# Ordering of the first weight splits on GpSimd against the last S5 state work in the shared weight region

A Trainium2 kernel in raw Bass, reviewed for correctness before it was run.

## The reference

~~~python
import math
import jax, jax.numpy as jnp
from jax import lax
import numpy as np
D_MODEL = 1024
BATCH = 1
SEQ = 1024
DEPTH = 2
DEC_BATCH = 8
DEC_SEQ = 1
PAST_LEN = 256
PAGE_SIZE = 128
N_A_LAYERS = DEPTH // 2
N_B_LAYERS = DEPTH - N_A_LAYERS
GROUP_SIZE = 16
N_GROUPS = D_MODEL // GROUP_SIZE
STATE_DIM = 64
N_HEADS = 8
HEAD_DIM = D_MODEL // N_HEADS // 2
ROT_DIM = HEAD_DIM // 4
ROPE_THETA = 500000.0
D_FF = ((8 * D_MODEL // 3 + 255) // 256) * 256
Q_BLOCK = 128
EPS = 1e-5
NEG = -1e30
kernel_name = "yoco_s5_diffattn_step"
def rmsnorm(x, g):
    xf = x.astype(jnp.float32)
    r = lax.rsqrt(jnp.mean(xf * xf, axis=-1, keepdims=True) + EPS)
    return (xf * r * g.astype(jnp.float32)).astype(x.dtype)
def rope_partial(x, pos):
    inv = ROPE_THETA ** (-jnp.arange(0, ROT_DIM, 2, dtype=jnp.float32) / ROT_DIM)
    ang = pos.astype(jnp.float32)[:, None] * inv[None, :]
    cos = jnp.cos(ang)[None, :, None, None, :]
    sin = jnp.sin(ang)[None, :, None, None, :]
    xf = x.astype(jnp.float32)
    half = ROT_DIM // 2
    x1, x2, xp = xf[..., :half], xf[..., half:ROT_DIM], xf[..., ROT_DIM:]
    out = jnp.concatenate([x1 * cos - x2 * sin, x2 * cos + x1 * sin, xp], axis=-1)
    return out.astype(x.dtype)
def swiglu(h, wg, wu, wd):
    return (jax.nn.silu(h @ wg) * (h @ wu)) @ wd
def s5_mixer(u, h0_re, h0_im, a_re, a_im, log_dt, b_re, b_im, c_re, c_im, d, w_ga, w_gb):
    bsz, seqlen, _ = u.shape
    f32 = jnp.float32
    a_re = a_re.astype(f32); a_im = a_im.astype(f32)
    dt = jnp.exp(log_dt.astype(f32))[:, None]
    mag = jnp.exp(dt * a_re)
    ang = dt * a_im
    abar_re = mag * jnp.cos(ang)
    abar_im = mag * jnp.sin(ang)
    den = a_re * a_re + a_im * a_im
    nr = abar_re - 1.0
    ni = abar_im
    f_re = (nr * a_re + ni * a_im) / den
    f_im = (ni * a_re - nr * a_im) / den
    b_re = b_re.astype(f32); b_im = b_im.astype(f32)
    bbar_re = f_re[..., None] * b_re - f_im[..., None] * b_im
    bbar_im = f_re[..., None] * b_im + f_im[..., None] * b_re
    ug = u.astype(f32).reshape(bsz, seqlen, N_GROUPS, GROUP_SIZE)
    bu_re = jnp.einsum("blgh,gph->blgp", ug, bbar_re)
    bu_im = jnp.einsum("blgh,gph->blgp", ug, bbar_im)
    ar = jnp.broadcast_to(abar_re, bu_re.shape)
    ai = jnp.broadcast_to(abar_im, bu_re.shape)
    def combine(e1, e2):
        ar1, ai1, br1, bi1 = e1
        ar2, ai2, br2, bi2 = e2
        return (ar2 * ar1 - ai2 * ai1,
                ar2 * ai1 + ai2 * ar1,
                ar2 * br1 - ai2 * bi1 + br2,
                ar2 * bi1 + ai2 * br1 + bi2)
    acum_re, acum_im, hs_re, hs_im = lax.associative_scan(combine, (ar, ai, bu_re, bu_im), axis=1)
    h0r = h0_re.astype(f32)[:, None]
    h0i = h0_im.astype(f32)[:, None]
    h_re = hs_re + acum_re * h0r - acum_im * h0i
    h_im = hs_im + acum_re * h0i + acum_im * h0r
    y = (jnp.einsum("blgp,ghp->blgh", h_re, c_re.astype(f32))
         - jnp.einsum("blgp,ghp->blgh", h_im, c_im.astype(f32)))
    y = y.reshape(bsz, seqlen, D_MODEL) + d.astype(f32) * u.astype(f32)
    z = jax.nn.gelu(y).astype(u.dtype)
    out = (z @ w_ga) * jax.nn.sigmoid(z @ w_gb)
    return out, h_re[:, -1].astype(h0_re.dtype), h_im[:, -1].astype(h0_im.dtype)
def diff_attention(q, k, v, q_pos, k_pos, lam):
    s = jnp.einsum("bqhcd,bkhcd->bhcqk", q, k, preferred_element_type=jnp.float32) * (HEAD_DIM ** -0.5)
    mask = k_pos[None, :] <= q_pos[:, None]
    s = jnp.where(mask, s, NEG)
    p = jax.nn.softmax(s, axis=-1)
    w = p[:, :, 0] - lam * p[:, :, 1]
    return jnp.einsum("bhqk,bkhe->bqhe", w.astype(v.dtype), v)
def trunk(x, pos, h0_re, h0_im, attend, p):
    bsz, seqlen, _ = x.shape
    new_re, new_im = [], []
    k = v = None
    for layer in range(DEPTH):
        h = rmsnorm(x, p["mix_norm"][layer])
        if layer < N_A_LAYERS:
            i = layer
            y, hr, hi = s5_mixer(h, h0_re[i], h0_im[i], p["ssm_a_re"][i], p["ssm_a_im"][i],
                                 p["ssm_log_dt"][i], p["ssm_b_re"][i], p["ssm_b_im"][i],
                                 p["ssm_c_re"][i], p["ssm_c_im"][i], p["ssm_d"][i],
                                 p["glu_w_a"][i], p["glu_w_b"][i])
            new_re.append(hr)
            new_im.append(hi)
        else:
            j = layer - N_A_LAYERS
            if k is None:
                kv_in = rmsnorm(x, p["kv_norm"])
                k = rope_partial((kv_in @ p["w_k"]).reshape(bsz, seqlen, N_HEADS, 2, HEAD_DIM), pos)
                v = (kv_in @ p["w_v"]).reshape(bsz, seqlen, N_HEADS, 2 * HEAD_DIM)
            q = rope_partial((h @ p["w_q"][j]).reshape(bsz, seqlen, N_HEADS, 2, HEAD_DIM), pos)
            lam_init = 0.8 - 0.6 * math.exp(-0.3 * layer)
            lam = (jnp.exp(jnp.sum(p["lambda_q1"][j].astype(jnp.float32) * p["lambda_k1"][j].astype(jnp.float32)))
                   - jnp.exp(jnp.sum(p["lambda_q2"][j].astype(jnp.float32) * p["lambda_k2"][j].astype(jnp.float32)))
                   + lam_init)
            o = attend(q, k, v, pos, lam)
            o = rmsnorm(o, p["subln"][j]) * (1.0 - lam_init)
            y = o.reshape(bsz, seqlen, D_MODEL) @ p["w_o"][j]
        x = x + y
        x = x + swiglu(rmsnorm(x, p["ffn_norm"][layer]), p["ffn_w_gate"][layer],
                       p["ffn_w_up"][layer], p["ffn_w_down"][layer])
    return rmsnorm(x, p["final_norm"]), k, v, jnp.stack(new_re), jnp.stack(new_im)
def setup_inputs(seed: int = 0) -> dict:
    key = jax.random.key(seed)
    ks = jax.random.split(key, 40)
    nrm = jax.random.normal
    n_pages = PAST_LEN // PAGE_SIZE
    n_used = DEC_BATCH * n_pages
    n_phys = n_used + max(1, n_used // 4)
    hd2 = N_HEADS * 2 * HEAD_DIM
    inp = {}
    inp["x_prompt"] = nrm(ks[0], (BATCH, SEQ, D_MODEL), jnp.float32)
    inp["x_sample"] = nrm(ks[1], (DEC_BATCH, DEC_SEQ, D_MODEL), jnp.float32)
    inp["cache_k"] = nrm(ks[2], (n_phys, PAGE_SIZE, N_HEADS, 2, HEAD_DIM), jnp.float32)
    inp["cache_v"] = nrm(ks[3], (n_phys, PAGE_SIZE, N_HEADS, 2 * HEAD_DIM), jnp.float32)
    inp["state_ssm_re"] = 0.1 * nrm(ks[4], (N_A_LAYERS, DEC_BATCH, N_GROUPS, STATE_DIM), jnp.float32)
    inp["state_ssm_im"] = 0.1 * nrm(ks[5], (N_A_LAYERS, DEC_BATCH, N_GROUPS, STATE_DIM), jnp.float32)
    inp["page_table"] = jax.random.permutation(ks[6], n_phys)[:n_used].reshape(DEC_BATCH, n_pages).astype(jnp.int32)
    inp["mix_norm"] = 1.0 + 0.01 * nrm(ks[7], (DEPTH, D_MODEL), jnp.float32)
    inp["ffn_norm"] = 1.0 + 0.01 * nrm(ks[8], (DEPTH, D_MODEL), jnp.float32)
    inp["kv_norm"] = 1.0 + 0.01 * nrm(ks[9], (D_MODEL,), jnp.float32)
    inp["final_norm"] = 1.0 + 0.01 * nrm(ks[10], (D_MODEL,), jnp.float32)
    inp["ssm_a_re"] = -0.5 + 0.01 * nrm(ks[11], (N_A_LAYERS, N_GROUPS, STATE_DIM), jnp.float32)
    inp["ssm_a_im"] = (math.pi * jnp.arange(STATE_DIM, dtype=jnp.float32)[None, None, :]
                       + 0.01 * nrm(ks[12], (N_A_LAYERS, N_GROUPS, STATE_DIM), jnp.float32))
    inp["ssm_log_dt"] = jax.random.uniform(ks[13], (N_A_LAYERS, N_GROUPS), jnp.float32,
                                           math.log(0.001), math.log(0.1))
    inp["ssm_b_re"] = nrm(ks[14], (N_A_LAYERS, N_GROUPS, STATE_DIM, GROUP_SIZE), jnp.float32) * (2 * GROUP_SIZE) ** -0.5
    inp["ssm_b_im"] = nrm(ks[15], (N_A_LAYERS, N_GROUPS, STATE_DIM, GROUP_SIZE), jnp.float32) * (2 * GROUP_SIZE) ** -0.5
    inp["ssm_c_re"] = nrm(ks[16], (N_A_LAYERS, N_GROUPS, GROUP_SIZE, STATE_DIM), jnp.float32) * STATE_DIM ** -0.5
    inp["ssm_c_im"] = nrm(ks[17], (N_A_LAYERS, N_GROUPS, GROUP_SIZE, STATE_DIM), jnp.float32) * STATE_DIM ** -0.5
    inp["ssm_d"] = nrm(ks[18], (N_A_LAYERS, D_MODEL), jnp.float32)
    inp["glu_w_a"] = nrm(ks[19], (N_A_LAYERS, D_MODEL, D_MODEL), jnp.float32) * D_MODEL ** -0.5
    inp["glu_w_b"] = nrm(ks[20], (N_A_LAYERS, D_MODEL, D_MODEL), jnp.float32) * D_MODEL ** -0.5
    inp["w_q"] = nrm(ks[21], (N_B_LAYERS, D_MODEL, hd2), jnp.float32) * D_MODEL ** -0.5
    inp["w_k"] = nrm(ks[22], (D_MODEL, hd2), jnp.float32) * D_MODEL ** -0.5
    inp["w_v"] = nrm(ks[23], (D_MODEL, hd2), jnp.float32) * D_MODEL ** -0.5
    inp["lambda_q1"] = 0.1 * nrm(ks[24], (N_B_LAYERS, HEAD_DIM), jnp.float32)
    inp["lambda_k1"] = 0.1 * nrm(ks[25], (N_B_LAYERS, HEAD_DIM), jnp.float32)
    inp["lambda_q2"] = 0.1 * nrm(ks[26], (N_B_LAYERS, HEAD_DIM), jnp.float32)
    inp["lambda_k2"] = 0.1 * nrm(ks[27], (N_B_LAYERS, HEAD_DIM), jnp.float32)
    inp["subln"] = 1.0 + 0.01 * nrm(ks[28], (N_B_LAYERS, 2 * HEAD_DIM), jnp.float32)
    inp["w_o"] = nrm(ks[29], (N_B_LAYERS, hd2, D_MODEL), jnp.float32) * hd2 ** -0.5
    inp["ffn_w_gate"] = nrm(ks[30], (DEPTH, D_MODEL, D_FF), jnp.float32) * D_MODEL ** -0.5
    inp["ffn_w_up"] = nrm(ks[31], (DEPTH, D_MODEL, D_FF), jnp.float32) * D_MODEL ** -0.5
    inp["ffn_w_down"] = nrm(ks[32], (DEPTH, D_FF, D_MODEL), jnp.float32) * D_FF ** -0.5
    return inp
def reference(x_prompt, x_sample, cache_k, cache_v, state_ssm_re, state_ssm_im, page_table,
              mix_norm, ffn_norm, kv_norm, final_norm,
              ssm_a_re, ssm_a_im, ssm_log_dt, ssm_b_re, ssm_b_im, ssm_c_re, ssm_c_im, ssm_d,
              glu_w_a, glu_w_b, w_q, w_k, w_v, lambda_q1, lambda_k1, lambda_q2, lambda_k2,
              subln, w_o, ffn_w_gate, ffn_w_up, ffn_w_down):
    p = dict(mix_norm=mix_norm, ffn_norm=ffn_norm, kv_norm=kv_norm, final_norm=final_norm,
             ssm_a_re=ssm_a_re, ssm_a_im=ssm_a_im, ssm_log_dt=ssm_log_dt,
             ssm_b_re=ssm_b_re, ssm_b_im=ssm_b_im, ssm_c_re=ssm_c_re, ssm_c_im=ssm_c_im, ssm_d=ssm_d,
             glu_w_a=glu_w_a, glu_w_b=glu_w_b, w_q=w_q, w_k=w_k, w_v=w_v,
             lambda_q1=lambda_q1, lambda_k1=lambda_k1, lambda_q2=lambda_q2, lambda_k2=lambda_k2,
             subln=subln, w_o=w_o, ffn_w_gate=ffn_w_gate, ffn_w_up=ffn_w_up, ffn_w_down=ffn_w_down)
    def attend_prompt(q, k, v, pos, lam):
        bsz, seqlen = q.shape[0], q.shape[1]
        nb = seqlen // Q_BLOCK
        qb = jnp.moveaxis(q.reshape(bsz, nb, Q_BLOCK, N_HEADS, 2, HEAD_DIM), 1, 0)
        pb = pos.reshape(nb, Q_BLOCK)
        ob = lax.map(lambda a: diff_attention(a[0], k, v, a[1], pos, lam), (qb, pb))
        return jnp.moveaxis(ob, 0, 1).reshape(bsz, seqlen, N_HEADS, 2 * HEAD_DIM)
    pos_p = jnp.arange(SEQ, dtype=jnp.int32)
    h0_p = jnp.zeros((N_A_LAYERS, x_prompt.shape[0], N_GROUPS, STATE_DIM), state_ssm_re.dtype)
    y_prompt, k_prompt, v_prompt, ssm_re_prompt, ssm_im_prompt = trunk(
        x_prompt, pos_p, h0_p, h0_p, attend_prompt, p)
    dec_b = x_sample.shape[0]
    n_pages = page_table.shape[1]
    past_len = n_pages * PAGE_SIZE
    past_k = cache_k[page_table].reshape(dec_b, past_len, N_HEADS, 2, HEAD_DIM)
    past_v = cache_v[page_table].reshape(dec_b, past_len, N_HEADS, 2 * HEAD_DIM)
    def attend_sample(q, k, v, pos, lam):
        k_all = jnp.concatenate([past_k.astype(k.dtype), k], axis=1)
        v_all = jnp.concatenate([past_v.astype(v.dtype), v], axis=1)
        k_pos = jnp.arange(past_len + q.shape[1], dtype=jnp.int32)
        return diff_attention(q, k_all, v_all, pos, k_pos, lam)
    pos_s = PAST_LEN + jnp.arange(DEC_SEQ, dtype=jnp.int32)
    y_sample, k_sample, v_sample, ssm_re_sample, ssm_im_sample = trunk(
        x_sample, pos_s, state_ssm_re, state_ssm_im, attend_sample, p)
    return (y_prompt, y_sample, k_prompt, v_prompt, ssm_re_prompt, ssm_im_prompt,
            k_sample, v_sample, ssm_re_sample, ssm_im_sample)
_drawn_inputs = setup_inputs
def setup_inputs(seed=0):
    import zlib
    import numpy as np
    out = dict(_drawn_inputs(seed))
    spreads = {}
    factors = {'mix_norm': 5.482,
     'ffn_norm': 5.882,
     'kv_norm': 21.031,
     'final_norm': 33.244,
     'ssm_a_re': 16.05,
     'lambda_q1': 5.705,
     'lambda_k1': 8.0,
     'subln': 64.0,
     'lambda_k2': 2.887}
    for name, (base, spread) in spreads.items():
        noise = np.random.default_rng([zlib.crc32(name.encode()), seed]).standard_normal(out[name].shape)
        drawn = base * np.exp(spread * noise) if base else spread * noise
        out[name] = __import__('jax').numpy.asarray(drawn.astype(out[name].dtype))
    for name, factor in factors.items():
        out[name] = (out[name] * factor).astype(out[name].dtype)
    return out
~~~

## The kernel before

This version failed with a data race:

~~~text
RaceCondition: Single-core race (core 0)
WRITE(w_hi_51) without proper synchronization with prior op READ(H1_118) which is DVE instruction #318, but this WRITE is only synchronized with DVE instructions through #317.
Prior Instruction I-3477 : DVE TensorCopy wait:S[s5_h]>=8 out=[dt.float32@fin_144_set+24:[[64, 128], [1, 8]]] in=[dt.float32@H1_118_set+136:[[2192, 128], [137, 8]]] 
Current Instruction I-928 :  PL TensorCopy wait:S[w_in0]>=16 out=[dt.float32r@w_hi_51_set:[[4096, 128], [1, 1024]]] in=[dt.float32@w_raw_50_set:[[4096, 128], [1, 1024]]]  update:S[w_hi_done]++1
~~~

Parts that the change does not touch are left out, as marked.

~~~python
import math
from contextlib import ExitStack
import numpy as np
import concourse.bass as bass
from concourse import mybir
F32 = mybir.dt.float32
F32R = mybir.dt.float32r
BF16 = mybir.dt.bfloat16
I32 = mybir.dt.int32
ALU = mybir.AluOpType
ACT = mybir.ActivationFunctionType
AXX = mybir.AxisListType.X
ds = bass.ds
P = 128
DM = 1024
KT = DM // P
SEQ = 1024
NS = 8
T = SEQ + NS
NC = 3
CW = T // NC
TB = CW // 4
DFF = 2816
FT = DFF // P
NIT = FT // 2
NH = 8
HC = 16
HD = 64
ROT = 16
EPS = 1e-5
PAGE = 128
NPG = 2
NG = 64
ST = 64
L = 8
NB = SEQ // L
PAIRS = NG // 2
PARTS = 4
PP = PAIRS // PARTS
GP = NG // PARTS
KQ = KT // PARTS
NW = 9
NJ, NI = 16, 8
NN = NW + NJ + NI
BW = NS + NB
HW_ = NS + 1 + NB
UW = 2 * NS + NB
XCH = 8
LAM_INIT = 0.8 - 0.6 * math.exp(-0.3)
TWO_PI = 2.0 * math.pi
MAGIC = 12582912.0
# ... lines 52 to 55 left out
SIN_SCALE = 6.283185
PI_SCALE = 3.1415925
HALF_PI = 1.57079625
N_UNITS = 2 * KT + 2 * (3 * FT) + 3 * KT + KT
SEG1 = 108
U_GLU, U_FFN0 = 0, 2 * KT
U_KVQ = U_FFN0 + 3 * FT
U_O = U_KVQ + 3 * KT
U_FFN1 = U_O + KT
GL0, DN0, OP0 = 3, 8, 6
def build(nc, d):
    ctx = ExitStack()
    with ctx:
# ... lines 69 to 80 left out
        def sem(name):
            return ctx.enter_context(nc.semaphore(name))
        X_AT = top[0]
        X = place("X", [P, KT, T], F32)
        RAW_AT = top[0]
# ... lines 86 to 116 left out
        ACT_AT = top[0]
        act_hi = place("act_hi", [P, KT, T], F32R)
        act_lo = place("act_lo", [P, KT, T], F32R)
        HID_AT = top[0]
        hid_hi = place("hid_hi", [P, 2, 2, T], F32R)
        hid_lo = place("hid_lo", [P, 2, 2, T], F32R)
        MISC_AT = top[0]
        END = nc.sbuf_usable_end
# ... lines 125 to 128 left out
        R = place("R", [P, T], F32, misc)
        gate = place("gate", [P, NC, CW], F32, misc)
        Z = nc.alloc_sbuf_tensor_at("Z", [P, KT, T], F32, offset=HID_AT)
        Y = nc.alloc_sbuf_tensor_at("Y", [P, KT, T], F32, offset=ACT_AT)
# ... lines 133 to 157 left out
        H = [place(f"H{i}", [P, 2, PP, HW_], F32, x) for i, x in ((0, ra), (1, rw))]
# ... lines 159 to 162 left out
        RT = place("RT", [P, PP, 2, P], F32, rb)
# ... lines 164 to 169 left out
        TM = place("TM", [P, PP, 2, P], F32, rb)
# ... lines 171 to 204 left out
        O = nc.alloc_sbuf_tensor_at("O", [P, NH, KT, P], F32, offset=HID_AT)
# ... lines 206 to 220 left out
        pair = [ctx.enter_context(nc.psum_tensor(f"pair{i}", [P, 1024], F32)) for i in range(4)]
# ... lines 222 to 241 left out
        s5_t, s5_rt, s5_k, s5_kc = (sem(x) for x in ("s5_t", "s5_rt", "s5_k", "s5_kc"))
        s5_v, s5_vs, s5_vsc, s5_h, s5_fin = (sem(x) for x in ("s5_v", "s5_vs", "s5_vsc", "s5_h", "s5_fin"))
        s5_y, s5_gelu = sem("s5_y"), sem("s5_gelu")
        s5_ti = sem("s5_ti")
# ... lines 246 to 267 left out
        op_ready, op_added = sem("op_ready"), sem("op_added")
        d_wp, d_row, d_ot = sem("d_wp"), sem("d_row"), sem("d_ot")
        q_zero, on_r, on_p = sem("q_zero"), sem("on_r"), sem("on_p")
        d_sc, d_hi, d_lo = sem("d_sc"), sem("d_hi"), sem("d_lo")
        passed = sem("passed")
        y_done, y_out = sem("y_done"), sem("y_out")
        block = ctx.enter_context(nc.Block())
        n_const = [0, 0]
        slots = [(tt % 4, tt in (0, 1, 2 * KT, 2 * KT + 1)) for tt in range(3 * KT)]
        n_out = [16 * sum(1 for s, r in slots if s == x and not r) for x in range(4)]
        def bc(ap, axis, shape):
            return ap.unsqueeze(axis).to_broadcast(shape)
        def cs(n):
            return slice(n * CW, (n + 1) * CW)
        def settle(eng):
            eng.sem_inc(passed, 1)
        class Chain:
            def __init__(self, eng, own, base=0, settle=False):
                self.eng, self.own, self.base, self.n, self.settle = eng, own, base, 0, settle
            def add(self, ins):
                self.n += 1
                ins.then_inc(self.own, 1)
            def sync(self):
                self.eng.wait_ge(self.own, self.base + self.n)
                if self.settle:
                    settle(self.eng)
            def step(self, ins):
                self.add(ins)
                self.sync()
        def attention_steps(eng, step):
            for c in range(3):
                step(c, 0, c)
            with eng.Fori(0, 3) as t:
                for c in range(3, 19):
                    step(t * 16 + c, t * 2 + c // 8, c)
            for c in range(51, 64):
                step(c, c // 8, c)
        @block.sync
        def _(sp):
            def const(dst, src, late=1):
                n_const[late] += 16
                sp.dma_start(dst, src).then_inc(const_in if late else const0_in, 16)
            const(a_in[:], d["s_abc"], 0)
            const(nvec[:], d["c_nvec"], 0)
            for dst, src in ((b_in, "s_b"), (gb, "s_gb"), (c_in, "s_c")):
                sp.dma_start(dst[:], d[src]).then_inc(b_loaded, 16)
            for j in range(XCH):
                g0 = (j % 2) * (GP // 2)
                sp.dma_start(ublk[j // 2][:, g0:g0 + GP // 2, :], d["x_b"][:, j * (GP // 2):(j + 1) * (GP // 2), :]
                             ).then_inc(xb_in[j], 16)
                if j == 0:
                    const(blk1[:], d["c_blk"])
                    const(ident[:], d["c_ident"])
                    const(negid[:], d["c_negid"])
                    const(d32[:], d["s_d"])
                    const(delta[:], d["c_delta"])
                    const(h0[:], d["s_h0"])
            const(ones[:], d["c_ones"])
            const(gains[:], d["gains"])
            const(identb[:], d["c_identb"])
            const(maskb[:], d["c_maskb"])
            for j in range(4):
                const(lamv[:, j, :], d["lam"][j:j + 1, :].to_broadcast([P, HD]))
            const(gsub[:], d["subln"])
            const(sel[:], d["c_sel"])
            const(pairsel[:], d["c_pairsel"])
            const(evenodd[:], d["c_evenodd"])
            const(eye8[:], d["c_eye8"])
            const(ptab[:], d["page_table"])
            z_v = d["z"].rearrange("(q g h) t -> q h g t", q=PARTS, g=GP)
            z_k = d["z"].rearrange("(k p) t -> p k t", p=P)
            def store_z(q, g0, g1, done):
                sp.wait_ge(s5_gelu, done)
                for s in range(L):
                    sp.dma_start(z_v[q, :, g0:g1, s * NB:(s + 1) * NB], zblk[16 * s:16 * s + 16, g0:g1, NS:BW]
                                 ).then_inc(z_out, 16)
                sp.dma_start(z_v[q, :, g0:g1, SEQ:T], zblk[0:16, g0:g1, 0:NS]).then_inc(z_out, 16)
            sp.wait_ge(s5_zero, 1)
            for q in range(PARTS):
                sp.wait_ge(s5_kc, 2 * q + 2)
                if q:
                    sp.wait_ge(s5_y, 8 * q)
                for n in range(L):
                    for g2 in range(2):
                        sp.dma_start(TM[16 * n:16 * n + 16, :, g2, (L - 1 - n) * 16:P],
                                     Kc[16 * g2:16 * g2 + 16, :, 0:(n + 1) * 16]).then_inc(t_in, 16)
                if q == PARTS - 1:
                    sp.wait_ge(t_in, 256 * PARTS)
                    sp.wait_ge(s5_sb, PARTS)
                    sp.wait_ge(s5_h, 2 * (PARTS - 1))
                    for r in range(4):
                        sp.dma_start(w_raw[:, r, :], d["w"][r]).then_inc(w_in[r], 16)
                    sp.wait_ge(z_out, 144 * (PARTS - 1))
                    sp.wait_ge(s5_vs, PARTS)
                    sp.dma_start(Z[:, 0:2], z_k[:, 0:2]).then_inc(z_in[0], 16)
                    sp.wait_ge(s5_fin, 1)
                    sp.dma_start(Z[:, 2:6], z_k[:, 2:6]).then_inc(z_in[1], 16)
                    sp.dma_start(d["ssm_p"], fin[:]).then_inc(ssm_out, 16)
                    sp.dma_start(d["ssm_s"], hs[:]).then_inc(ssm_out, 16)
                if q < PARTS - 1:
                    store_z(q, 0, GP, 8 * q + 8)
                else:
                    store_z(q, 0, GP // 2, 8 * q + 4)
                    store_z(q, GP // 2, GP, 8 * q + 8)
            for x in range(2):
                sp.wait_ge(z_out, 144 * (PARTS + x))
                sp.dma_start(Z[:, 6 + x:7 + x], z_k[:, 6 + x:7 + x]).then_inc(z_in[2], 16)
            for n in range(NC):
                sp.dma_start(X[:, :, cs(n)], d["x_t"].rearrange("(k p) t -> p k t", p=P)[:, :, cs(n)]
                             ).then_inc(x_in[n], 16)
            def load_units(first, last):
                with sp.Fori(0, (last - first) // 4) as b:
                    for r in range(4):
                        sp.wait_ge(w_split, b * 4 + (first + r - 3))
                        sp.dma_start(w_raw[:, r, :],
                                     d["w"][ds(b * 4 + (first + r), 1)].rearrange("o p n -> (o p) n")
                                     ).then_inc(w_in[r], 16)
            load_units(4, SEG1)
            for x in range(4):
                sp.wait_ge(kv_out[x], n_out[x])
            sp.wait_ge(rope_out, 64)
            sp.wait_ge(kv_evicted, 6 * 3 * KT // 2)
            sp.wait_ge(w_split, SEG1)
            k_v = d["kt"].rearrange("m (h c j) t -> h c m j t", h=NH, c=2)
            q_v = d["qt"].rearrange("m (h c j) t -> h c m j t", h=NH, c=2)
            def load_head(h, par):
                for c in range(2):
                    rows = slice(64 * c, 64 * c + 64)
                    for dst, src in ((kh[rows, par, :], k_v), (qz[rows, par, c, :], q_v)):
                        sp.dma_start(dst,
                                     src[ds(h, 1), c, :, :, 0:SEQ].rearrange("o m j t -> (o m) j t")
                                     ).then_inc(hd_in[par], 16)
                sp.dma_start(vT[:, par, :], d["vt"][ds(h, 1), :, 0:SEQ].rearrange("o e t -> (o e) t")
                             ).then_inc(hd_in[par], 16)
            def load_keys(b, par):
                sp.wait_ge(d_red, b * 2 + 1)
                sp.dma_start(qb[:, par, :], d["qrow"][ds(b, 1), :].to_broadcast([P, DM])
                             ).then_inc(kpg_in[0], 16)
                for j in range(NPG):
                    page = sp.value_load(ptab[0:1, ds(b * 2 + j, 1)], min_val=0, max_val=d["n_pages"] - 1)
                    sp.dma_start(kpg[:, j, :], d["cache_k"][ds(page, 1)].rearrange("o p n -> (o p) n")
                                 ).then_inc(kpg_in[j], 16)
            for par in range(2):
                load_head(par, par)
            sp.wait_ge(d_qrow, 1)
            sp.dma_start(d["qrow"], qrow[:].rearrange("b c m j -> b (c m j)")).then_inc(d_qout, 16)
            sp.wait_ge(d_qout, 16)
            with sp.Fori(0, NH // 2 - 1) as hh:
                for par in range(2):
                    load_keys(hh * 2 + par, par)
                    sp.wait_ge(a_o, hh * 16 + (8 * par + 8))
                    load_head(hh * 2 + (par + 2), par)
            for par in range(2):
                load_keys(NS - 2 + par, par)
            sp.wait_ge(d_red, 2 * NS + 1)
            def load_values(b, par):
                for j in range(NPG):
                    page = sp.value_load(ptab[0:1, ds(b * 2 + j, 1)], min_val=0, max_val=d["n_pages"] - 1)
                    sp.dma_start(vpg[:, 2 * par + j, :], d["cache_v"][ds(page, 1)].rearrange("o p n -> (o p) n")
                                 ).then_inc(vpg_in[2 * par + j], 16)
            def load_unit(u):
                sp.dma_start(w_raw[:, u % 4, :], d["w"][u]).then_inc(w_in[u % 4], 16)
            for par in range(2):
                load_values(par, par)
            sp.wait_ge(a_vt, NH)
            load_unit(SEG1)
            load_unit(SEG1 + 1)
            for b in range(2, NS):
                sp.wait_ge(d_o, b - 1)
                load_values(b, b % 2)
            sp.wait_ge(d_o, NS)
            load_unit(SEG1 + 2)
            load_unit(SEG1 + 3)
            load_units(SEG1 + 4, N_UNITS)
            for n in range(NC):
                sp.wait_ge(y_done, 8 * n + 8)
                sp.dma_start(d["y_t"].rearrange("(k p) t -> p k t", p=P)[:, :, cs(n)], Y[:, :, cs(n)]
                             ).then_inc(y_out, 16)
            sp.wait_ge(y_out, 16 * NC)
            sp.wait_ge(ssm_out, 32)
        @block.gpsimd
        def _(pool):
            g = nc.gpsimd
            def split(u, r, q, first):
                pool.wait_ge(w_in[r], q * 16 + 16)
                if not first:
                    pool.wait_ge(w_used, u - 2)
                    settle(pool)
                g.tensor_copy(w_hi[:, r, :], w_raw[:, r, :]).then_inc(w_hi_done, 1)
                pool.wait_ge(w_hi_done, u + 1)
                settle(pool)
                g.tensor_tensor(w_lo[:, r, :], w_raw[:, r, :], w_hi[:, r, :].bitcast(F32), ALU.subtract
                                ).then_inc(w_split, 1)
            def split_units(first, last):
                with pool.Fori(first // 4, last // 4) as b:
                    for r in range(4):
                        split(b * 4 + r, r, b, False)
            g.memset(bpad[:], 0.0).then_inc(s5_pad, 1)
            g.memset(dI[:], 0.0).then_inc(s5_pad, 1)
            g.memset(TM[:], 0.0).then_inc(s5_zero, 1)
            pool.wait_ge(s5_h, 2 * PARTS)
            pool.wait_ge(s5_y, 8 * PARTS)
            pool.wait_ge(s5_k, 2 * PARTS)
            for r in range(4):
                split(r, r, 0, True)
            split_units(4, SEG1)
            pool.wait_ge(kv_ready, 9 * KT // 2)
            pool.wait_ge(w_split, SEG1)
            g.memset(qz[64:P, :, 0, :], 0.0).then_inc(q_zero, 1)
            pool.wait_ge(q_zero, 1)
            g.memset(qz[0:64, :, 1, :], 0.0).then_inc(q_zero, 1)
            pool.wait_ge(q_zero, 2)
            with pool.Fori(0, NS // 2) as bb:
                for par in range(2):
                    for j in range(NPG):
                        if j == 0:
                            pool.wait_ge(kpg_in[0], bb * 64 + (32 * par + 32))
                        else:
                            pool.wait_ge(kpg_in[1], bb * 32 + (16 * par + 16))
                        settle(pool)
                        g.tensor_tensor(kpg[:, j, :], kpg[:, j, :], qb[:, par, :], ALU.mult).then_inc(d_mul, 1)
            pool.wait_ge(on_r, 1)
            for h in range(6):
                g.tensor_tensor(O[:, h], O[:, h], bc(orst[:, 8 * h:8 * h + 8], 2, [P, KT, P]), ALU.mult
                                ).then_inc(on_p, 1)
            split_units(SEG1, N_UNITS)
        @block.scalar
        def _(act):
            a = nc.scalar
            def square(v, i, k, n):
                if v or i >= 3:
                    act.wait_ge(nm_add, i + (24 * v - 2))
                a.activation(sq[:, n if v == 1 else i % 3, :], X[:, k, cs(n)], ACT.Square).then_inc(nm_sq, 1)
            def root(v, n):
                act.wait_ge(nm_ss, 3 * v + n + 1)
                a.activation(std[0:TB, n, :], bank[7][0:TB, 4 * n:4 * n + 4], ACT.Sqrt,
                             scale=1.0 / DM, bias=eps_t[0:TB, :]).then_inc(nm_std, 1)
            def row(v, n):
                act.wait_ge(nm_bc, 3 * v + n + 1)
                a.activation(R[:, cs(n)], bank[6][:, 0:CW], ACT.Copy).then_inc(nm_r, 1)
            def high(w, first, last):
                for i in range(first, last):
                    n, k = i // KT, i % KT
                    act.wait_ge(at_tmp, 24 * w + i + 1)
                    a.activation(act_hi[:, k, cs(n)], tmp[:, i % 4, :], ACT.Copy).then_inc(at_hi, 1)
            def norm_after(v, w, chunk):
                chunk(0)
                root(v, 0)
                chunk(1)
                row(v, 0)
                high(w, 0, 4)
                root(v, 1)
                high(w, 4, 8)
                chunk(2)
                row(v, 1)
                high(w, 8, 16)
                root(v, 2)
                row(v, 2)
                high(w, 16, 24)
            act.wait_ge(const0_in, n_const[0])
            a.activation(sm[:, 0, :], a_in[:, 2, :], ACT.Exp).then_inc(s5_act, 1)
            act.wait_ge(s5_small, 1)
            a.activation(decay[:], decay[:], ACT.Exp).then_inc(s5_act, 1)
            act.wait_ge(s5_small, 2)
            a.activation(sinT[:, :, 0:NW], sinT[:, :, 0:NW], ACT.Sin, scale=SIN_SCALE)
            a.activation(cosT[:], cosT[:], ACT.Sin, scale=SIN_SCALE).then_inc(s5_act, 1)
            for j in range(XCH):
                g0 = (j % 2) * (GP // 2)
                act.wait_ge(xb_in[j], 16)
                if j == 0:
                    act.wait_ge(s5_small, 3)
                if j >= 2:
                    act.wait_ge(nb_ss, j - 1)
                a.activation(sqb[:, j % 2], ublk[j // 2][:, g0:g0 + GP // 2, :], ACT.Square).then_inc(nb_sq, 1)
            act.wait_ge(nb_ss, XCH)
            a.activation(stdb[:], bank[6][:, 0:UW], ACT.Sqrt, scale=1.0 / DM, bias=eps_t[:]).then_inc(nb_std, 1)
            def tables(q):
                CB, SB = CBs[q % 2], SBs[q % 2]
                flat = [x[:].rearrange("p a i j -> p (a i j)") for x in (CB, SB, CBt)]
                act.wait_ge(s5_sum, q + 1)
                if q:
                    act.wait_ge(s5_sb, q)
                a.activation(flat[1], flat[0], ACT.Sin, scale=PI_SCALE).then_inc(s5_sin, 1)
                a.activation(flat[2], flat[0], ACT.Sin, scale=HALF_PI).then_inc(s5_sin, 1)
                act.wait_ge(s5_sin, 2 * q + 2)
                a.activation(flat[2], flat[2], ACT.Square).then_inc(s5_sq, 1)
                a.activation(flat[0], flat[1], ACT.Square).then_inc(s5_sq, 1)
                act.wait_ge(s5_sq, 2 * q + 2)
                a.activation(flat[2], flat[2], ACT.Identity, scale=-2.0, bias=one_t[:])
                a.activation(flat[0], flat[0], ACT.Identity, scale=-2.0, bias=one_t[:]).then_inc(s5_cb, 1)
            def padded(q):
                act.wait_ge(s5_bb, q + 1)
                if q == 0:
                    act.wait_ge(s5_pad, 1)
                if q >= 2:
                    act.wait_ge(s5_k, 2 * (q - 1))
                for g2 in range(2):
                    rows = slice(64 * g2, 64 * g2 + 64)
                    last = a.activation(bpad[rows, q % 2, :, :, g2, :], bbar[rows, q % 2, 0:2], ACT.Copy)
                last.then_inc(s5_bp, 1)
            def turned(q):
                if q:
                    act.wait_ge(s5_vs, q)
                for r in range(4):
                    act.wait_ge(s5_t, 4 * q + r + 1)
                    a.activation(RT[:, 2 * r:2 * r + 2, :, :].rearrange("p a c n -> p (a c n)"),
                                 bank[4 + r], ACT.Copy).then_inc(s5_rt, 1)
            def samples(q):
                act.wait_ge(s5_vs, q + 1)
                if q >= 2:
                    act.wait_ge(s5_h, 2 * (q - 1))
                a.activation(vsb[:, q % 2].rearrange("p a x b -> p (a x b)"), bank[7][:, 0:2 * PP * NS], ACT.Copy
                             ).then_inc(s5_vsc, 1)
            def kernel_out(q):
                if q:
                    act.wait_ge(t_in, 256 * q)
                for r in range(2):
                    act.wait_ge(s5_k, 2 * q + r + 1)
                    a.activation(Kc[:, 4 * r:4 * r + 4, :].rearrange("p a n -> p (a n)"), bank[4 + r][0:32, :], ACT.Copy
                                 ).then_inc(s5_kc, 1)
            def gelu(q, first, last):
                if q and not first:
                    act.wait_ge(z_out, 144 * q)
                for r in range(first, last):
                    act.wait_ge(s5_y, 8 * q + r + 1)
                    a.activation(zblk[:].rearrange("p (a y) n -> p a y n", y=2)[:, 2 * (r // 2):2 * (r // 2) + 2, r % 2, :],
                                 bank[4 + r % 4][:, 0:2 * BW].rearrange("p (a n) -> p a n", a=2),
                                 ACT.Gelu_apprx_tanh).then_inc(s5_gelu, 1)
            padded(0)
            tables(0)
            turned(0)
            samples(0)
            kernel_out(0)
            tables(1)
            def z_high(k):
                act.wait_ge(z_in[0 if k < 2 else 1 if k < 6 else 2], 32 if k == 7 else 16)
                a.activation(act_hi[:, k, 0:SEQ].rearrange("p (b s) -> p b s", s=L),
                             Z[:, k, 0:SEQ].rearrange("p (s b) -> p b s", s=L), ACT.Copy)
                a.activation(act_hi[:, k, SEQ:T], Z[:, k, SEQ:T], ACT.Copy).then_inc(z_hi, 1)
            for q in range(PARTS):
                if q + 1 < PARTS:
                    padded(q + 1)
                    turned(q + 1)
                    samples(q + 1)
                gelu(q, 0, 4)
                if q == PARTS - 1:
                    act.wait_ge(s5_fin, 1)
                    z_high(0)
                    z_high(1)
                gelu(q, 4, 8)
                if q + 1 < PARTS:
                    kernel_out(q + 1)
                if q + 2 < PARTS:
                    tables(q + 2)
            for k in range(2, KT):
                z_high(k)
            def glu(m, n):
                act.wait_ge(gl_ready, m * 3 + (n + 1))
                a.activation(gate[:, n, :], bank[2 * n + 1][:, 0:CW], ACT.Sigmoid).then_inc(gl_sig, 1)
                act.wait_ge(gl_done, m * 3 + (GL0 + n + 1))
                act.wait_ge(nm_add, m * 3 + (24 + n - 2))
                settle(act)
                a.activation(sq[:, n, :], X[:, ds(m, 1), cs(n)].rearrange("p o t -> p (o t)"), ACT.Square
                             ).then_inc(nm_sq, 1)
            with act.Fori(0, KT - 1) as m:
                for n in range(NC):
                    glu(m, n)
            def ffn_gate(f, tile, base):
                t = tile % 2
                par = (tile // 2) % 2
                for n in range(NC):
                    i = base + (3 * tile + n)
                    act.wait_ge(gu_ready, i + 1)
                    a.activation(gate[:, n, :], bank[2 * n][:, 0:CW], ACT.Silu).then_inc(gu_silu, 1)
                    act.wait_ge(hid_tmp, i + 1)
                    a.activation(hid_hi[:, par, t, cs(n)], tmp[:, n, :], ACT.Copy).then_inc(hid_hi_s, 1)
            def ffn(f):
                for t in range(2):
                    ffn_gate(f, t, 66 * f)
                with act.Fori(0, (NIT - 1) // 2) as b:
                    for t in range(4):
                        ffn_gate(f, t + 2, b * 12 + 66 * f)
            def norm_after_down(f, v, w):
                for q in range(24):
                    act.wait_ge(dn_added, DN0 + 240 + 264 * f + q + 1)
                    square(v, q, q % 8, q // 8)
                    if q == 12:
                        root(v, 0)
                    if q == 15:
                        row(v, 0)
                    if q == 20:
                        root(v, 1)
                    if q >= 16 and w:
                        high(w, q - 16, q - 15)
                row(v, 1)
                if w:
                    high(w, 8, 16)
                root(v, 2)
                row(v, 2)
                if w:
                    high(w, 16, 24)
# ... lines 669 to 777 left out
        def _(dve):
# ... lines 779 to 912 left out
            def angles(q):
                pr = slice(q * PP, q * PP + PP)
                if q >= 2:
                    dve.wait_ge(s5_h, 2 * (q - 1))
                tt(CBs[q % 2][:], bc(sinT[:, pr, NW + NJ:NN], 3, S4), bc(sinT[:, pr, NW:NW + NJ], 2, S4), ALU.add
                   ).then_inc(s5_sum, 1)
            def sines(q):
                SB = SBs[q % 2]
# ... lines 921 to 957 left out
            def states(q):
                pr, Hq = slice(q * PP, q * PP + PP), H[q % 2]
                CB, SB = CBs[q % 2], SBs[q % 2]
# ... lines 961 to 969 left out
                for m in range(2):
                    dve.wait_ge(s5_v, 2 * q + m + 1)
                    if q or m:
                        dve.wait_ge(s5_h, 2 * q + m)
                    am = slice(4 * m, 4 * m + 4)
                    cb, sb_ = (x[:, am].rearrange("p a i j -> p (a i j)") for x in (CB, SB))
# ... lines 976 to 997 left out
                    c.add(tt(h_r, h_r, tw[:, 0], ALU.subtract))
                    tt(h_i, h_i, tw[:, 1], ALU.add).then_inc(s5_h, 1)
                dve.wait_ge(s5_h, 2 * q + 2)
                for x in range(2):
                    last = v_.tensor_copy(fin[:, x, pr, :], Hq[:, x, :, HW_ - 1:HW_])
                if q == PARTS - 1:
                    last.then_inc(s5_fin, 1)
            def inputs(q):
                tt(ublk[q][:], ublk[q][:], bc(Rb[:], 1, [P, GP, UW]), ALU.mult).then_inc(u_done, 1)
# ... lines 1007 to 1237 left out
        def _(pe):
# ... lines 1239 to 1342 left out
            def outputs_s5(q):
# ... lines 1344 to 1347 left out
                for it in range(4):
                    pe.wait_ge(s5_h, 2 * q + it // 2 + 1)
                    if it >= 2:
                        pe.wait_ge(s5_gelu, 8 * q + 2 * it - 2)
# ... lines 1352 to 1578 left out
def constants():
# ... lines 1580 to 1586 left out
    return {
        "c_nvec": np.tile(nvec, (P, 1)),
# ... lines 1589 to 1592 left out
        "c_delta": np.tile(np.eye(16, dtype=f), (2, 1)),
# ... lines 1594 to 1598 left out
        "c_eye8": np.tile(np.eye(NS, dtype=f).reshape(1, 64), (P, 1)),
# ... lines 1600 to 1621 left out
def kernel(x_prompt, x_sample, cache_k, cache_v, state_ssm_re, state_ssm_im, page_table,
# ... lines 1623 to 1669 left out
    for name, a in arrays.items():
        feed[name] = np.ascontiguousarray(a)
        d[name] = nc.dram_tensor(name, a.shape, mybir.dt.from_np(a.dtype), kind="ExternalInput").ap()
    for name, shape in outs.items():
        d[name] = nc.dram_tensor(name, shape, F32, kind="ExternalOutput").ap()
    for name, shape in scratch.items():
        d[name] = nc.dram_tensor(name, shape, F32, kind="Internal").ap()
# ... lines 1677 to 1687 left out
~~~

## The change

The weight buffers share SBUF with S5 scratch such as `H1`, so GpSimd must not write its first `w_hi` and `w_lo` slots until the S5 phase has finished with that memory. The change makes GpSimd wait on `s5_fin`, which the Vector engine raises with its last copy of the final states out of `H1`. It replaces the wait on the eighth `s5_h`, which comes before those copies. The waits on `s5_y` and `s5_k` stay and cover the TensorE readers.

~~~diff
--- before.py
+++ after.py
@@ -464,9 +464,9 @@
                         split(b * 4 + r, r, b, False)
             g.memset(bpad[:], 0.0).then_inc(s5_pad, 1)
             g.memset(dI[:], 0.0).then_inc(s5_pad, 1)
             g.memset(TM[:], 0.0).then_inc(s5_zero, 1)
-            pool.wait_ge(s5_h, 2 * PARTS)
+            pool.wait_ge(s5_fin, 1)
             pool.wait_ge(s5_y, 8 * PARTS)
             pool.wait_ge(s5_k, 2 * PARTS)
             for r in range(4):
                 split(r, r, 0, True)
~~~

## The check

The check is the build for the chip, then a run in the instruction-level simulator with its race detector on. The run must end, and the outputs must be finite and agree with the reference within bounds. The ways it can end:

A. it passes
B. a data race: two accesses to the same memory (SBUF, PSUM or DRAM) that nothing orders, a PSUM bank conflict among them
C. a semaphore race: a wait that different increments can meet, or an increment or clear that is not ordered with a wait and can change what the wait sees
D. deadlock or hang: instructions wait on each other for ever, whether the build finds the cycle, the simulator stops, or the run times out
E. NaN or inf turns up in an output or on the way
F. wrong values: finite, but they differ from the reference by more than the check allows
G. a read of memory that was never written or still holds another tile's data, or an access out of bounds
H. the build refuses the kernel: no space, an operand or instruction that the hardware rules do not allow, or a check of the builder such as low-precision accumulation
I. the chip stops the program with an error

## The review, before the run

**The reported pair.** The earlier reader is `v_.tensor_copy(fin[:, x, pr, :], Hq[:, x, :, HW_ - 1:HW_])`. `HW_` is 8 + 1 + 128 = 137, so source offset 136 with stride 137 is the `x = 0` copy, Vector instruction #318. For q = 3 the destination offset is 3·8 = 24, which also matches `fin+24`. Instruction #317 is the last `tt(h_i, ...).then_inc(s5_h, 1)`, which is all that `s5_h >= 8` proves.

The `x = 1` copy is #319. `last` points at it, and `last.then_inc(s5_fin, 1)` runs only when `q == PARTS - 1`. The VectorE queue is strict FIFO and the increment fires on completion. `s5_fin >= 1` therefore covers #318 and #319, which closes the reported pair.

**What dropping `s5_h` could lose.** Nothing. The copies follow `dve.wait_ge(s5_h, 2 * q + 2)`, which is 8 at q = 3. The new wait therefore implies the old one, along with every earlier Vector access to scratch.

**Semaphore counts.**
- `s5_fin` has one visible increment, and SP, ACT and now GpSimd wait for 1. No visible line clears it.
- `s5_y` is 8 per quarter, so 32. `s5_k` is 2 per quarter, so 8. Both waits are unchanged.

**Deadlock.** GpSimd issues its three memsets before the wait. `states(3)` depends on TensorE, ACT and earlier Vector work, and no visible wait there needs `w_split` or `w_hi_done`. SP issues the four `w_raw` loads before its own `s5_fin` wait. No cycle appears.

**Other readers under `w_hi` and `w_lo`.**
- TensorE reads of `H1` and other operands end with `s5_y >= 32`.
- `Kc` and the `t_in` transfers are covered through `w_in[0]`, because SP waits `t_in >= 256 * PARTS` before loading `w_raw`.
- ACT's `padded(3)` comes before the TensorE work behind `s5_k`.
- ACT's last `gelu` calls and the `zblk` stores are not covered by the GpSimd waits. This is safe only if `zblk` lies outside the weight region. The same holds for `fin` and `hs`. Those placements are not shown.

**Weight ring.** Unit u loads into `w_raw` slot r after `w_split >= u - 3`, so unit u-4 has been fully split. `split` waits `w_used >= u - 2` before reusing `w_hi[:, r]` and takes `w_hi_done >= u + 1` before reading it back. `SEG1` = 108 and `N_UNITS` = 180 are both multiples of 4, so the slots line up.

**Least trusted place.** This is the tail of the last quarter, which the earlier run did not reach. Both halves of `store_z` for q = 3 are issued before `sp.wait_ge(z_out, 144 * (PARTS + x))`. At x = 0 the wait is for 576 while up to 720 can arrive. `z_in[2]` likewise carries two loads, with waits at 16 and 32.

The Trainium skill's page "DMA: Bandwidth & Descriptors" warns that two DMAs in flight on one semaphore make a partial count ambiguous. For the weight ring the code keeps one semaphore per slot. In its favour, the two halves are separated by four more gelus and two `z_high` calls, so the first half should land first in simulated time. A strict checker could still object.

**ACT writing `act_hi[:, 0:2]` early.** `z_high(0)` starts after `gelu(3, 0, 4)` and `s5_fin`, while TensorE may still be on `it = 3`. That overlap began before GpSimd's first split, and the earlier report named only the `H1` pair.

**Numerics, shapes and space.** The diff changes no operand, shape or placement. The hi/lo split is untouched: `w_lo` is `w_raw` minus the rounded `w_hi`. No new uninitialised read arises. The later phases cannot be confirmed from the failed run or fully from the visible lines.

Chances: A 0.65, B 0.14, C 0.07, D 0.03, E 0.02, F 0.05, G 0.02, H 0.01, I 0.01.

Forecast: A

## The result

The version failed with a semaphore race.

~~~text
SemaphoreRace: SP (I-345) waits for semaphore $167 z_out >= 576, which can be met by SP (I-325) (incremented it to 448), SP (I-326) (incremented it to 464), SP (I-327) (incremented it to 480), SP (I-328) (incremented it to 496), SP (I-329) (incremented it to 512), SP (I-330) (incremented it to 528), SP (I-331) (incremented it to 544), SP (I-332) (incremented it to 560), SP (I-333) (incremented it to 576) and also by SP (I-335) (incremented it to 592), SP (I-336) (incremented it to 608), SP (I-337) (incremented it to 624), SP (I-338) (incremented it to 640), SP (I-339) (incremented it to 656), SP (I-340) (incremented it to 672), SP (I-341) (incremented it to 688), SP (I-342) (incremented it to 704), SP (I-343) (incremented it to 720): on hardware the wait may pass after either.
~~~

## The repair

A later version passed the same check. Against the failing version:

~~~diff
--- before.py
+++ after.py
@@ -237,19 +237,20 @@
         s5_small = sem("s5_small")
         s5_zero = sem("s5_zero")
         s5_w, s5_g = sem("s5_w"), sem("s5_g")
         s5_sum, s5_sin, s5_sq, s5_cb, s5_sb = (sem(x) for x in ("s5_sum", "s5_sin", "s5_sq", "s5_cb", "s5_sb"))
         s5_bb, s5_bp = sem("s5_bb"), sem("s5_bp")
         s5_t, s5_rt, s5_k, s5_kc = (sem(x) for x in ("s5_t", "s5_rt", "s5_k", "s5_kc"))
         s5_v, s5_vs, s5_vsc, s5_h, s5_fin = (sem(x) for x in ("s5_v", "s5_vs", "s5_vsc", "s5_h", "s5_fin"))
         s5_y, s5_gelu = sem("s5_y"), sem("s5_gelu")
         s5_ti = sem("s5_ti")
-        z_in = [sem(f"z_in{i}") for i in range(3)]
+        z_in = [sem(f"z_in{i}") for i in range(4)]
+        z_last = [sem(f"z_last{i}") for i in range(2)]
         t_in, z_out, ssm_out = (sem(x) for x in ("t_in", "z_out", "ssm_out"))
         z_hi, z_lo = sem("z_hi"), sem("z_lo")
         gl_ready, gl_sig, gl_mul, gl_done = (sem(x) for x in ("gl_ready", "gl_sig", "gl_mul", "gl_done"))
         gu_ready, gu_silu, hid_tmp, hid_hi_s, hid_lo_s = (
             sem(x) for x in ("gu_ready", "gu_silu", "hid_tmp", "hid_hi_s", "hid_lo_s"))
         dn_ready, dn_added = sem("dn_ready"), sem("dn_added")
         kv_ready, kv_evicted, kv_roped = sem("kv_ready"), sem("kv_evicted"), sem("kv_roped")
         kv_out = [sem(f"kv_out{i}") for i in range(4)]
         rope_in, rope_out = sem("rope_in"), sem("rope_out")
@@ -330,24 +331,24 @@
                 const(lamv[:, j, :], d["lam"][j:j + 1, :].to_broadcast([P, HD]))
             const(gsub[:], d["subln"])
             const(sel[:], d["c_sel"])
             const(pairsel[:], d["c_pairsel"])
             const(evenodd[:], d["c_evenodd"])
             const(eye8[:], d["c_eye8"])
             const(ptab[:], d["page_table"])
             z_v = d["z"].rearrange("(q g h) t -> q h g t", q=PARTS, g=GP)
             z_k = d["z"].rearrange("(k p) t -> p k t", p=P)
-            def store_z(q, g0, g1, done):
+            def store_z(q, g0, g1, done, stored):
                 sp.wait_ge(s5_gelu, done)
                 for s in range(L):
                     sp.dma_start(z_v[q, :, g0:g1, s * NB:(s + 1) * NB], zblk[16 * s:16 * s + 16, g0:g1, NS:BW]
-                                 ).then_inc(z_out, 16)
-                sp.dma_start(z_v[q, :, g0:g1, SEQ:T], zblk[0:16, g0:g1, 0:NS]).then_inc(z_out, 16)
+                                 ).then_inc(stored, 16)
+                sp.dma_start(z_v[q, :, g0:g1, SEQ:T], zblk[0:16, g0:g1, 0:NS]).then_inc(stored, 16)
             sp.wait_ge(s5_zero, 1)
             for q in range(PARTS):
                 sp.wait_ge(s5_kc, 2 * q + 2)
                 if q:
                     sp.wait_ge(s5_y, 8 * q)
                 for n in range(L):
                     for g2 in range(2):
                         sp.dma_start(TM[16 * n:16 * n + 16, :, g2, (L - 1 - n) * 16:P],
                                      Kc[16 * g2:16 * g2 + 16, :, 0:(n + 1) * 16]).then_inc(t_in, 16)
@@ -359,25 +360,25 @@
                         sp.dma_start(w_raw[:, r, :], d["w"][r]).then_inc(w_in[r], 16)
                     sp.wait_ge(z_out, 144 * (PARTS - 1))
                     sp.wait_ge(s5_vs, PARTS)
                     sp.dma_start(Z[:, 0:2], z_k[:, 0:2]).then_inc(z_in[0], 16)
                     sp.wait_ge(s5_fin, 1)
                     sp.dma_start(Z[:, 2:6], z_k[:, 2:6]).then_inc(z_in[1], 16)
                     sp.dma_start(d["ssm_p"], fin[:]).then_inc(ssm_out, 16)
                     sp.dma_start(d["ssm_s"], hs[:]).then_inc(ssm_out, 16)
                 if q < PARTS - 1:
-                    store_z(q, 0, GP, 8 * q + 8)
+                    store_z(q, 0, GP, 8 * q + 8, z_out)
                 else:
-                    store_z(q, 0, GP // 2, 8 * q + 4)
-                    store_z(q, GP // 2, GP, 8 * q + 8)
+                    store_z(q, 0, GP // 2, 8 * q + 4, z_last[0])
+                    store_z(q, GP // 2, GP, 8 * q + 8, z_last[1])
             for x in range(2):
-                sp.wait_ge(z_out, 144 * (PARTS + x))
-                sp.dma_start(Z[:, 6 + x:7 + x], z_k[:, 6 + x:7 + x]).then_inc(z_in[2], 16)
+                sp.wait_ge(z_last[x], 144)
+                sp.dma_start(Z[:, 6 + x:7 + x], z_k[:, 6 + x:7 + x]).then_inc(z_in[2 + x], 16)
             for n in range(NC):
                 sp.dma_start(X[:, :, cs(n)], d["x_t"].rearrange("(k p) t -> p k t", p=P)[:, :, cs(n)]
                              ).then_inc(x_in[n], 16)
             def load_units(first, last):
                 with sp.Fori(0, (last - first) // 4) as b:
                     for r in range(4):
                         sp.wait_ge(w_split, b * 4 + (first + r - 3))
                         sp.dma_start(w_raw[:, r, :],
                                      d["w"][ds(b * 4 + (first + r), 1)].rearrange("o p n -> (o p) n")
@@ -594,19 +595,19 @@
                                  bank[4 + r % 4][:, 0:2 * BW].rearrange("p (a n) -> p a n", a=2),
                                  ACT.Gelu_apprx_tanh).then_inc(s5_gelu, 1)
             padded(0)
             tables(0)
             turned(0)
             samples(0)
             kernel_out(0)
             tables(1)
             def z_high(k):
-                act.wait_ge(z_in[0 if k < 2 else 1 if k < 6 else 2], 32 if k == 7 else 16)
+                act.wait_ge(z_in[0 if k < 2 else 1 if k < 6 else k - 4], 16)
                 a.activation(act_hi[:, k, 0:SEQ].rearrange("p (b s) -> p b s", s=L),
                              Z[:, k, 0:SEQ].rearrange("p (s b) -> p b s", s=L), ACT.Copy)
                 a.activation(act_hi[:, k, SEQ:T], Z[:, k, SEQ:T], ACT.Copy).then_inc(z_hi, 1)
             for q in range(PARTS):
                 if q + 1 < PARTS:
                     padded(q + 1)
                     turned(q + 1)
                     samples(q + 1)
                 gelu(q, 0, 4)
~~~

## Which parts matter

Each of these was run through the same check:

- only the part of the repair at lines 246 to 246 (from `z_in = [sem(f"z_in{i}") for i in range(3)]`) of the failing version: failed with a semaphore race, as before
- only the part of the repair at lines 603 to 603 (from `act.wait_ge(z_in[0 if k < 2 else 1 if k < 6 else 2], 32 if k == 7 else`) of the failing version: was refused by the build ("IndexError: list index out of range /   line 1677, in kernel: build(nc, d) /   line 494, in build: @block.scalar")
- the repair without its part at lines 343 to 344 (from `).then_inc(z_out, 16)`) of the failing version: deadlocked ("DeadlockException: Deadlock detected! / simulate(): machine quiescent with 44 timeline(s) still parked — deadlock: /   core 0 I-1336: parked on SemWait { wait: SyncWait { sync_type: semaphore, id: 165, ant_name: Some("z_in2"), wait_mode: sem_ge_imm, wait_value: Some(16), wait_reg: None }, receive_overhead_ns: 8 }")
- the repair without its part at lines 603 to 603 (from `act.wait_ge(z_in[0 if k < 2 else 1 if k < 6 else 2], 32 if k == 7 else`) of the failing version: deadlocked ("DeadlockException: Deadlock detected! / simulate(): machine quiescent with 45 timeline(s) still parked — deadlock: /   core 0 I-1339: parked on SemWait { wait: SyncWait { sync_type: semaphore, id: 165, ant_name: Some("z_in2"), wait_mode: sem_ge_imm, wait_value: Some(32), wait_reg: None }, receive_overhead_ns: 8 }")

## Why

**The fault.** `store_z` puts every store of the S5 output on one semaphore, `z_out`. Each call issues eight stores in its loop and one more, so 9 × 16 = 144. Quarters 0 to 2 bring the total to 432. The last quarter calls it twice:

- `store_z(q, 0, GP // 2, 8 * q + 4)` raises `z_out` from 432 to 576.
- `store_z(q, GP // 2, GP, 8 * q + 8)` raises it from 576 to 720.

Only after both calls does SP reach `sp.wait_ge(z_out, 144 * (PARTS + x))`. At x = 0 the target is 576, which is meant to say that the first half has landed. By then all eighteen stores have been issued.

The second call waits on `s5_gelu` and never on `z_out`. Nothing therefore orders the second nine increments after the first nine, or after the wait. The tool lists this directly. I-325 to I-333 reach 448 to 576, I-335 to I-343 reach 592 to 720, and the wait I-345 for 576 can be met by increments from either group.

The other visible `z_out` targets do not have this flaw. SP waits for 432 before it issues any store of the last quarter. ACT's `act.wait_ge(z_out, 144 * q)` precedes the gelus that let quarter q's stores start. At x = 1 the target of 720 is the whole total.

**Relation to the change.** The change to `s5_fin` did not create this. The same SP lines were in the version before it, whose run stopped at the `H1` race. That race is not reported again, and the passing version keeps the `s5_fin` wait.

**The repair.** The two halves of the last quarter now raise `z_last[0]` and `z_last[1]`, and SP waits with `sp.wait_ge(z_last[x], 144)`. Each target equals everything its semaphore can receive, so only nine completed stores can meet it. This cures the ordering and does not merely silence the check.

The parts run separately fit this:

- Declaring the new semaphores alone failed as before.
- Without the `.then_inc(stored, 16)` lines the run deadlocked. In code order SP waits on `z_last[0]` before it loads `Z[:, 6:7]`. No store raises `z_last[0]` in that version, so the load is never issued. The reported waiter on `z_in2` for 16 fits ACT's `z_high` for k = 6, which needs that load.

**The `z_in` half.** The repair also gives the k = 6 and k = 7 loads separate semaphores. Before it, both raised `z_in[2]`, with ACT waiting for 16 and then 32. SP issues the second load without waiting for the first load to land or for ACT to pass its wait on it, so the wait for 16 has the same shape as the reported fault.

The part runs do not decide whether this half was needed. Without its consumer line at 603 the run deadlocked on `z_in2` for 32, because that semaphore then receives only 16. The consumer line alone gave an `IndexError`, because `z_in` still had three entries. Both results show only that the pieces must go together. The `z_out` separation with `z_in` left as it was is not run.

## On a chip

It could do harm on a chip: the page "DMA: Bandwidth & Descriptors" says that with two DMAs in flight on one semaphore, early engine completions of the later one can fill the count, and that stale reads were measured. Here the load of `Z[:, 6:7]` could then read rows of the DRAM scratch `z` that the first half has not finished writing, giving wrong values with no error. The wait on `s5_gelu` between the halves makes this a matter of timing, and no run shown measured it on a chip.

## The review in hindsight

The review found the exact place and the right numbers: "At x = 0 the wait is for 576 while up to 720 can arrive." It even cited the rule about a shared semaphore, yet gave C 0.07 and forecast A.

The step that went wrong is "so the first half should land first in simulated time". Likely timing was taken as ordering, without looking for a wait that enforces it. The visible code settles this before any run. The second `store_z` call begins with `sp.wait_ge(s5_gelu, done)`, and no `z_out` wait stands between the two calls. The earlier `sp.wait_ge(z_out, 144 * (PARTS - 1))` shows the contrast, since SP passes it before issuing any further store.

The work on the changed line was right: `s5_fin` covers both final copies, the `H1` race did not return, and the passing version keeps that wait. The `z_in[2]` suspicion was reasonable, but no run shown decides it.

## What to carry to other kernels

When a wait targets less than the total a DMA semaphore will receive, list every DMA on it, from any engine, that can be issued before the wait passes; if their increments together exceed the target, and nothing waits for the counted transfers' completion before the others are issued, the wait does not say which transfers landed. Work placed between two DMAs is not an order unless something waits for the first one's completion before the second is issued. After a reported race is fixed, look at the code beyond the point where the earlier run stopped.
